# A change to a kernel

A Trainium2 kernel in Tile for eight cores. Each change is traced through the code before it is run; then its result is given, and at the end why.

## The inputs

From the reference program:

~~~python
D_MODEL = 4096
BATCH = 1
SEQ = 256
DEPTH = 1
A_KDIM = 128
A_VDIM = 128
A_WIDTH = D_MODEL // 2
A_HEADS = A_WIDTH // A_VDIM
A_KWIDTH = A_HEADS * A_KDIM
CHUNK = 64
B_HEAD_DIM = 128
B_WIDTH = D_MODEL // 2
B_HEADS = B_WIDTH // (2 * B_HEAD_DIM)
B_QK_WIDTH = B_HEADS * 2 * B_HEAD_DIM
Q_BLOCK = 128
NORM_EPS = 1e-6
SUBLN_EPS = 1e-5
NEG_INF = -1e30
kernel_name = "hgrn2_diffattn_gated_hybrid"
_drawn_inputs = setup_float32
def setup_float32(seed: int = 0) -> dict:
    key = jax.random.key(0)
    ks = jax.random.split(key, 16)
    n_in = 2 * A_KWIDTH + 2 * A_WIDTH + 2 * B_QK_WIDTH + 2 * B_WIDTH + 2 * D_MODEL
    f32 = jnp.float32
    return {
        "x": jax.random.normal(ks[0], (BATCH, SEQ, D_MODEL), f32),
        "norm_w": 1.0 + 0.02 * jax.random.normal(ks[1], (DEPTH, D_MODEL), f32),
        "w_in": jax.random.normal(ks[2], (DEPTH, D_MODEL, n_in), f32) * D_MODEL ** -0.5,
        "lower_bound_table": 1.0 + 0.1 * jax.random.normal(ks[3], (DEPTH + 1, A_KWIDTH), f32),
        "hgrn_norm_w": 1.0 + 0.02 * jax.random.normal(ks[4], (DEPTH, A_VDIM), f32),
        "lambda_q1": 0.1 * jax.random.normal(ks[5], (DEPTH, B_HEAD_DIM), f32),
        "lambda_k1": 0.1 * jax.random.normal(ks[6], (DEPTH, B_HEAD_DIM), f32),
        "lambda_q2": 0.1 * jax.random.normal(ks[7], (DEPTH, B_HEAD_DIM), f32),
        "lambda_k2": 0.1 * jax.random.normal(ks[8], (DEPTH, B_HEAD_DIM), f32),
        "subln_w": 1.0 + 0.02 * jax.random.normal(ks[9], (DEPTH, 2 * B_HEAD_DIM), f32),
        "w_branch_a": jax.random.normal(ks[10], (DEPTH, A_WIDTH, D_MODEL), f32) * A_WIDTH ** -0.5,
        "w_branch_b": jax.random.normal(ks[11], (DEPTH, B_WIDTH, D_MODEL), f32) * B_WIDTH ** -0.5,
        "w_out": jax.random.normal(ks[12], (DEPTH, D_MODEL, D_MODEL), f32) * D_MODEL ** -0.5,
        "final_w": 1.0 + 0.02 * jax.random.normal(ks[13], (D_MODEL,), f32),
    }
def setup_float32(seed=0):
    import zlib
    import numpy as np
    out = dict(_drawn_inputs(seed))
    spreads = {}
    factors = {'norm_w': 3.172,
     'hgrn_norm_w': 8.0,
     'lambda_q1': 2.817,
     'lambda_k2': 8.0,
     'subln_w': 8.0,
     'final_w': 2.882}
    for name, (base, spread) in spreads.items():
        noise = np.random.default_rng([zlib.crc32(name.encode()), seed]).standard_normal(out[name].shape)
        drawn = base * np.exp(spread * noise) if base else spread * noise
        out[name] = __import__('jax').numpy.asarray(drawn.astype(out[name].dtype))
    for name, factor in factors.items():
        out[name] = (out[name] * factor).astype(out[name].dtype)
    return out
def setup_inputs():
    return {k: jnp.asarray(v).astype(jnp.bfloat16) for k, v in setup_float32(0).items()}
~~~

## The kernel

This version passes the check below.

~~~python
import numpy as np
import concourse.bass as bass
import concourse.tile as tile
from concourse import mybir
F32 = mybir.dt.float32
BF16 = mybir.dt.bfloat16
I32 = mybir.dt.int32
ACTF = mybir.ActivationFunctionType
ALU = mybir.AluOpType
AX = mybir.AxisListType
CORES = ("core_a", "core_b", "hbm")
P = 128
KT = 32
D = 4096
LAM_INIT = 0.2
def input_shard_spec():
    return {
        "lower_bound_table": (None, CORES),
        "w_branch_a": (None, None, CORES),
        "w_branch_b": (None, None, CORES),
        "w_out": (None, None, CORES),
        "final_w": (CORES,),
    }
def _mask():
    p = np.arange(P)
    s, q = p[:, None], p[None, :]
    c = np.zeros((P, 192), np.float32)
    eye = np.eye(P, dtype=np.float32).view(np.uint32) >> 16
    c[:, 0:64] = (eye[:, 0::2] | (eye[:, 1::2] << 16)).astype(np.uint32).view(np.float32)
    c[:, 64:192] = ((s // 64 == q // 64) & (s <= q)).astype(np.float32)
    return c
def _bias():
    out = np.zeros((8, P, 384), np.float32)
    q = np.arange(P)[:, None]
    s = np.arange(P)[None, :]
    for h in range(8):
        slope = 2.0 ** (-(h + 1))
        diag = np.where(q >= s, -slope * (q - s), -1e30)
        off = -slope * (128 + q - s)
        out[h, :, 0:128] = diag
        out[h, :, 128:256] = off
        out[h, :, 256:384] = diag
    return out.reshape(8 * P, 384)
def kernel(tc, ins, outs):
    eng = mybir.EngineType
    with tc.manual_schedule(engines={eng.PE, eng.Activation, eng.DVE, eng.SP, eng.Pool}):
        _body(tc, ins, outs)
def _body(tc, ins, outs):
    nc = tc.nc
    x = ins["x"]
    w_in = ins["w_in"]
    out = outs[0]
    groups = [list(range(8))]
    mask_d = nc.inline_tensor(_mask(), name="hyb_mask")
    bias_d = nc.inline_tensor(_bias(), name="hyb_bias")
    wv = w_in[0][:, 0:16384].rearrange("(kt p) (g n) -> p kt g n", p=P, g=8)
    wgt = w_in[0][:, 16384:24576].rearrange("(kt p) (g n) -> p kt g n", p=P, g=2)
    x2 = x[0]
    xv = x2.rearrange("(t p) n -> p t n", p=P)
    const = tc.alloc_tile_pool(name="const", bufs=1)
    big = tc.alloc_tile_pool(name="big", bufs=1)
    wp = tc.alloc_tile_pool(name="wp", bufs=21)
    work = tc.alloc_tile_pool(name="work", bufs=1)
    f2p = tc.alloc_tile_pool(name="f2p", bufs=7)
    psum = tc.alloc_tile_pool(name="psum", bufs=1, space=bass.MemoryType.PSUM)
    def bank(i, shape, dtype=F32):
        return psum.tile(shape, dtype, name=f"ps{i}", tag=f"b{i}")
    wz = const.tile([P, 512], BF16, name="wz")
    nc.vector.memset(wz[:], 0.0)
    def warm(n, b):
        ps = bank(b, [P, 512])
        for _ in range(n):
            nc.tensor.matmul(ps[:], wz[:, 0:P], wz[:], start=True, stop=True, skip_group_check=True)
    xr = big.tile([P, KT, 256], BF16, name="xr", tag="xs")
    xT = big.tile([P, KT, 256], BF16, name="xT", tag="xT")
    nwr = const.tile([P, 1, KT], BF16, name="nwr")
    xgroups = [(0, 2), (2, 6), (6, 10), (10, 14), (14, 18), (18, 22), (22, 26), (26, 30), (30, 32)]
    def ldxt(eng, gi):
        a, b = xgroups[gi]
        eng.dma_start_transpose(out=xr[:, a:b, :], in_=x2[:, a * P:b * P])
    ldxt(nc.scalar, 0)
    nc.scalar.dma_start_transpose(out=nwr[:], in_=ins["norm_w"][0].rearrange("(k p) -> k p", p=P))
    pid = nc.sync.partition_id()
    w1t = []
    def ldw(kt):
        wt = wp.tile([P, 6, 256], BF16, name="w1", tag="w")
        for h in range(2):
            nc.sync.dma_start(
                out=wt[:, 3 * h:3 * h + 3, :],
                in_=wv[:, kt, 4 * h:4 * h + 3, bass.ds(pid * 256, 256)],
            )
        w1t.append(wt)
    ldw(0)
    for gi, (a, b) in enumerate(xgroups):
        for kt in range(a, b):
            if kt > 0:
                ldw(kt)
            if kt == b - (1 if gi == 0 else 2) and gi + 1 < len(xgroups):
                ldxt(nc.sync, gi + 1)
    warm(8, 0)
    nwt = const.tile([P, KT], F32, name="nwt")
    nc.vector.tensor_copy(out=nwt[:], in_=nwr[:, 0, :])
    sqa = const.tile([P, 256], F32, name="sqa")
    for gi, (a, b) in enumerate(xgroups):
        for kt in range(a, b):
            nc.vector.tensor_scalar(xT[:, kt, :], xr[:, kt, :], nwt[:, kt:kt + 1], None, ALU.mult)
        if gi == 3:
            mk = const.tile([P, 192], F32, name="mk")
            ident = mk[:, 0:64].bitcast(BF16)
            smask = mk[:, 64:192]
            nc.scalar.dma_start(out=mk[:], in_=mask_d[:, :])
            pid_a = nc.scalar.partition_id()
            lbr = const.tile([4, P], BF16, name="lbr")
            nc.scalar.dma_start(out=lbr[:], in_=ins["lower_bound_table"][:, :].rearrange("r (h p) -> (r h) p", p=P))
            hwr = const.tile([3, P], BF16, name="hwr")
            nc.scalar.dma_start(out=hwr[0:1, :], in_=ins["hgrn_norm_w"][:, :])
            nc.scalar.dma_start(out=hwr[1:3, :], in_=ins["subln_w"][0].rearrange("(h p) -> h p", p=P))
            lamr = const.tile([P, 4, P], BF16, name="lamr")
            for i, n in enumerate(["lambda_q1", "lambda_k1", "lambda_q2", "lambda_k2"]):
                nc.scalar.dma_start(out=lamr[:, i, :], in_=ins[n][0].partition_broadcast(P))
            bias = const.tile([P, 384], F32, name="bias")
            nc.scalar.dma_start(out=bias[:], in_=bias_d[bass.ds(pid_a * P, P), :])
        sqg = f2p.tile([P, 2, 256], F32, name="sqg", tag="f2")
        sqh = f2p.tile([P, 2, 256], F32, name="sqh", tag="f2") if b - a == 4 else None
        for i, q in enumerate((sqg, sqh)):
            if q is None:
                continue
            nc.scalar.activation(q[:], xr[:, a + 2 * i:a + 2 * i + 2, :], ACTF.Square)
            if gi == 0:
                nc.gpsimd.tensor_tensor(out=sqa[:], in0=q[:, 0, :], in1=q[:, 1, :], op=ALU.add)
            else:
                for j in range(2):
                    nc.gpsimd.tensor_tensor(out=sqa[:], in0=sqa[:], in1=q[:, j, :], op=ALU.add)
    acc = None
    def pass1(kt):
        w = w1t[kt]
        first, last = kt == 0, kt == KT - 1
        for g in (0, 1, 3, 4):
            for c in range(2):
                nc.tensor.matmul(
                    acc[g][:, c * 256:(c + 1) * 256], w[:, g, c * P:(c + 1) * P], xT[:, kt, :],
                    start=first and c == 0, stop=last, skip_group_check=True,
                )
        for t in range(2):
            for c in range(2):
                nc.tensor.matmul(
                    acc[(2, 5)[t]][:, c * 256:(c + 1) * 256], xT[:, kt, t * P:(t + 1) * P], w[:, 3 * c + 2, :],
                    start=first and c == 0, stop=last, skip_group_check=True,
                )
    acc = [bank(i, [P, 512]) for i in range(6)]
    for kt in range(KT - 2):
        pass1(kt)
    epsn = const.tile([P, 2], F32, name="epsn")
    nc.gpsimd.memset(epsn[:, 0:1], 1e-6)
    nc.gpsimd.memset(epsn[:, 1:2], 1e-5)
    onesf = const.tile([P, P], F32, name="onesf")
    nc.gpsimd.memset(onesf[:], 1.0)
    ones_b = const.tile([P, P], BF16, name="ones_b")
    nc.gpsimd.memset(ones_b[:], 1.0)
    scanm = const.tile([P, 512], F32, name="scanm")
    nc.gpsimd.memset(scanm[:], 1.0)
    nc.gpsimd.memset(scanm[:].rearrange("p (c n) -> p c n", n=64)[:, :, 0:1], 0.0)
    hm = const.tile([P, 2], F32, name="hm")
    nc.gpsimd.memset(hm[:], 0.0)
    nc.gpsimd.memset(hm[0:64, 0:1], 1.0)
    nc.gpsimd.memset(hm[64:128, 1:2], 1.0)
    sc = work.tile([P, 4, P], BF16, name="sc")
    nc.gpsimd.memset(sc[:], 0.0)
    sqp = bank(6, [P, 260])
    nc.tensor.matmul(sqp[:, 0:256], onesf[:], sqa[:], start=True, stop=True, skip_group_check=True)
    for t in range(2):
        nc.tensor.matmul(
            sqp[:, 256 + t:257 + t], sqa[:, t * P:(t + 1) * P], onesf[:, 0:1], start=False, stop=True, skip_group_check=True
        )
    sv = const.tile([P, 258], F32, name="sv")
    nc.scalar.activation(sv[:], sqp[:, 0:258], ACTF.Sqrt, scale=1.0 / D, bias=epsn[:, 0:1])
    rall = const.tile([P, 258], F32, name="rall")
    nc.vector.reciprocal(rall[:], sv[:])
    rbc = rall[:, 0:256]
    rstd = rall[:, 256:258]
    prm = bank(7, [P, 8], BF16)
    nc.tensor.transpose(prm[:, 0:4], lbr[:], ident[0:4, 0:4])
    nc.tensor.transpose(prm[:, 4:7], hwr[:], ident[0:3, 0:3])
    lbs = const.tile([P, 4], F32, name="lbs")
    nc.vector.tensor_copy(out=lbs[:], in_=prm[:, 0:4])
    hw = const.tile([P, 3], F32, name="hw")
    nc.vector.tensor_copy(out=hw[:, 0:1], in_=prm[:, 4:5])
    nc.vector.tensor_scalar(hw[:, 1:3], prm[:, 5:7], 1.0 - LAM_INIT, None, ALU.mult)
    dlt = const.tile([P, 2], F32, name="dlt")
    nc.vector.tensor_tensor(out=dlt[:], in0=lbs[:, 0:2], in1=lbs[:, 2:4], op=ALU.subtract)
    lb = const.tile([P, 2], F32, name="lb")
    nc.scalar.activation(lb[:], dlt[:], ACTF.Sigmoid)
    lbn = const.tile([P, 2], F32, name="lbn")
    nc.scalar.activation(lbn[:], dlt[:], ACTF.Sigmoid, scale=-1.0)
    lp = const.tile([P, 2, P], F32, name="lp")
    nc.vector.tensor_tensor(out=lp[:], in0=lamr[:, 0:4:2, :], in1=lamr[:, 1:4:2, :], op=ALU.mult)
    lsum = const.tile([P, 2], F32, name="lsum")
    nc.vector.tensor_reduce(lsum[:], lp[:], axis=AX.X, op=ALU.add)
    for kt in range(KT - 2, KT):
        pass1(kt)
    def rb2(n):
        return rbc.unsqueeze(1).to_broadcast([P, n, 256])
    def v3(ap):
        return ap.rearrange("p (c n) -> p c n", n=256)
    def ld1b(i):
        wt = wp.tile([P, 4, 2, 256], BF16, name="w1b", tag="w")
        for g in range(2):
            nc.sync.dma_start(
                out=wt[:, :, g, :], in_=wv[:, 4 * i:4 * i + 4, 3 + 4 * g, bass.ds(pid * 256, 256)]
            )
        return wt
    z = f2p.tile([P, 512], F32, name="z", tag="f2")
    nc.vector.tensor_tensor(out=v3(z[:]), in0=v3(acc[1][:]), in1=rb2(2), op=ALU.mult)
    sp = f2p.tile([P, 512], F32, name="sp", tag="f2")
    nc.scalar.activation(sp[:], z[:], ACTF.Sigmoid)
    sn = f2p.tile([P, 512], F32, name="sn", tag="f2")
    nc.scalar.activation(sn[:], z[:], ACTF.Sigmoid, scale=-1.0)
    qT = work.tile([P, 512], BF16, name="qT")
    nc.vector.tensor_tensor(out=v3(qT[:]), in0=v3(acc[3][:]), in1=rb2(2), op=ALU.mult)
    kT = work.tile([P, 512], BF16, name="kT")
    nc.vector.tensor_tensor(out=v3(kT[:]), in0=v3(acc[4][:]), in1=rb2(2), op=ALU.mult)
    lf = f2p.tile([P, 512], F32, name="lf", tag="f2")
    for h in range(2):
        nc.scalar.activation(
            lf[:, h * 256:(h + 1) * 256], sp[:, h * 256:(h + 1) * 256], ACTF.Ln,
            scale=lbn[:, h:h + 1], bias=lb[:, h:h + 1],
        )
    qf = f2p.tile([P, 512], F32, name="qf", tag="f2")
    nc.vector.tensor_tensor(out=v3(qf[:]), in0=v3(acc[0][:]), in1=rb2(2), op=ALU.mult)
    lexp = const.tile([P, 2], F32, name="lexp")
    nc.scalar.activation(lexp[:], lsum[:], ACTF.Exp)
    vN = []
    for t in range(2):
        v = work.tile([P, 512], BF16, name=f"vN{t}")
        nc.scalar.activation(v[:], acc[(2, 5)[t]][:], ACTF.Copy, scale=rstd[:, t:t + 1])
        vN.append(v)
    bc = f2p.tile([P, 512], F32, name="bc", tag="f2")
    nc.vector.tensor_tensor_scan(bc[:], scanm[:], lf[:], 0.0, ALU.mult, ALU.add)
    lam = const.tile([P, 1], F32, name="lam")
    nc.vector.scalar_tensor_tensor(
        out=lam[:], in0=lexp[:, 0:1], scalar=LAM_INIT, in1=lexp[:, 1:2], op0=ALU.add, op1=ALU.subtract
    )
    eb = work.tile([P, 512], F32, name="eb")
    nc.scalar.activation(eb[:], bc[:], ACTF.Exp)
    enb = f2p.tile([P, 512], F32, name="enb", tag="f2")
    nc.scalar.activation(enb[:], bc[:], ACTF.Exp, scale=-1.0)
    st8 = {}
    def mix_scores():
        scale = 128.0 ** -0.5
        p32 = []
        rr = work.tile([P, 8], F32, name="rr")
        sps = []
        for i in range(2):
            s_ps = bank((3, 4)[i], [P, 384])
            c = i * 256
            nc.tensor.matmul(s_ps[:, 0:128], qT[:, c:c + P], kT[:, c:c + P], start=True, stop=True, skip_group_check=True)
            nc.tensor.matmul(s_ps[:, 128:384], qT[:, c + P:c + 256], kT[:, c:c + 256], start=False, stop=True, skip_group_check=True)
            sps.append(s_ps)
        for i in range(2):
            s_sb = work.tile([P, 384], F32, name=f"ssb{i}")
            nc.vector.scalar_tensor_tensor(
                out=s_sb[:], in0=sps[i][:], scalar=scale, in1=bias[:], op0=ALU.mult, op1=ALU.add
            )
            mx = work.tile([P, 4], F32, name=f"mx{i}")
            nc.vector.tensor_reduce(mx[:, 0:1], s_sb[:, 0:128], axis=AX.X, op=ALU.max, negate=True)
            nc.vector.tensor_reduce(mx[:, 1:2], s_sb[:, 128:384], axis=AX.X, op=ALU.max, negate=True)
            pe = work.tile([P, 384], F32, name=f"pe{i}")
            nc.scalar.activation(pe[:, 0:128], s_sb[:, 0:128], ACTF.Exp, bias=mx[:, 0:1], accum_out=rr[:, 2 * i:2 * i + 1])
            nc.scalar.activation(pe[:, 128:384], s_sb[:, 128:384], ACTF.Exp, bias=mx[:, 1:2], accum_out=rr[:, 2 * i + 1:2 * i + 2])
            p32.append(pe)
        qd = work.tile([P, 512], BF16, name="qd")
        nc.vector.tensor_tensor(out=qd[:], in0=qf[:], in1=eb[:], op=ALU.mult)
        kf = sn
        for h in range(2):
            hs = slice(h * 256, (h + 1) * 256)
            nc.vector.scalar_tensor_tensor(
                out=kf[:, hs], in0=sn[:, hs], scalar=lbn[:, h:h + 1], in1=enb[:, hs], op0=ALU.mult, op1=ALU.mult
            )
        ki = work.tile([P, 512], BF16, name="ki")
        nc.gpsimd.tensor_copy(out=ki[:], in_=kf[:])
        ke = work.tile([P, 512], BF16, name="ke")
        ebl = eb[:].rearrange("p (c n) -> p c n", n=64)[:, :, 63:64]
        nc.vector.tensor_tensor(
            out=ke[:].rearrange("p (c n) -> p c n", n=64),
            in0=kf[:].rearrange("p (c n) -> p c n", n=64),
            in1=ebl.to_broadcast([P, 8, 64]),
            op=ALU.mult,
        )
        nc.vector.reciprocal(rr[:, 4:8], rr[:, 0:4])
        nc.vector.tensor_scalar(rr[:, 6:8], rr[:, 6:8], lam[:, 0:1], None, ALU.mult)
        at = work.tile([P, 384], BF16, name="at")
        for t, sl in enumerate((slice(0, 128), slice(128, 384))):
            nc.vector.tensor_scalar(p32[1][:, sl], p32[1][:, sl], rr[:, 6 + t:7 + t], None, ALU.mult)
            nc.vector.scalar_tensor_tensor(
                out=at[:, sl], in0=p32[0][:, sl], scalar=rr[:, 4 + t:5 + t], in1=p32[1][:, sl],
                op0=ALU.mult, op1=ALU.subtract,
            )
        st8.update(qd=qd, ki=ki, ke=ke, at=at)
    def mix_ke():
        ke, ki, qd = st8["ke"], st8["ki"], st8["qd"]
        keps = bank(0, [P, 4, P], BF16)
        for i in range(4):
            nc.tensor.transpose(keps[:, i, :], ke[:, i * P:(i + 1) * P], ident)
        kep = []
        for hf in range(2):
            kk = work.tile([P, 4, P], BF16, name=f"kep{hf}")
            nc.vector.tensor_scalar(kk[:], keps[:], hm[:, hf:hf + 1], None, ALU.mult)
            kep.append(kk)
        scp = bank(1, [P, 4, P])
        for i in range(4):
            nc.tensor.matmul(
                scp[:, i, :], ki[:, i * P:(i + 1) * P], qd[:, i * P:(i + 1) * P],
                start=i == 0, stop=True, skip_group_check=True,
            )
        nc.vector.copy_predicated(
            sc[:], smask.bitcast(I32).unsqueeze(1).to_broadcast([P, 4, P]), scp[:]
        )
        st8["kep"] = kep
    def mix_upd():
        kep = st8["kep"]
        upd = [bank(2, [P, 3, P]), bank(5, [P, 3, P])]
        for h in range(2):
            for n in range(3):
                i = 2 * h + n // 2
                nc.tensor.matmul(
                    upd[h][:, n, :], kep[n % 2][:, i, :], vN[n // 2][:, h * P:(h + 1) * P],
                    start=n == 0, stop=True, skip_group_check=True,
                )
        st = []
        for h in range(2):
            sf = work.tile([P, 3, P], F32, name=f"sf{h}")
            nc.vector.tensor_copy(out=sf[:, 0, :], in_=upd[h][:, 0, :])
            for n in (1, 2):
                col = h * 256 + n * 64 + 63
                nc.vector.scalar_tensor_tensor(
                    out=sf[:, n, :], in0=sf[:, n - 1, :], scalar=eb[:, col:col + 1],
                    in1=upd[h][:, n, :], op0=ALU.mult, op1=ALU.add,
                )
            sb = work.tile([P, 3, P], BF16, name=f"sb{h}")
            nc.gpsimd.tensor_copy(out=sb[:], in_=sf[:])
            st.append(sb)
        st8["st"] = st
    def mix_atp():
        at = st8["at"]
        atp = bank(3, [P, 3, P], BF16)
        for i in range(3):
            nc.tensor.transpose(atp[:, i, :], at[:, i * P:(i + 1) * P], ident)
        aT = work.tile([P, 3, P], BF16, name="aT")
        nc.scalar.copy(aT[:], atp[:])
        st8["aT"] = aT
    def mix_ob():
        aT = st8["aT"]
        ob = bank(2, [P, 512])
        first = True
        for v in range(2):
            vs = slice(256 + v * P, 256 + (v + 1) * P)
            nc.tensor.matmul(ob[:, v * 256:v * 256 + P], vN[0][:, vs], aT[:, 0, :], start=first, stop=True, skip_group_check=True)
            first = False
            nc.tensor.matmul(ob[:, v * 256 + P:v * 256 + 256], vN[0][:, vs], aT[:, 1, :], start=False, stop=False, skip_group_check=True)
            nc.tensor.matmul(ob[:, v * 256 + P:v * 256 + 256], vN[1][:, vs], aT[:, 2, :], start=False, stop=True, skip_group_check=True)
        osqb = work.tile([P, 512], BF16, name="osqb")
        nc.scalar.activation(osqb[:], ob[:], ACTF.Square)
        st8.update(ob=ob, osqb=osqb)
    def mix_oa():
        st, qd = st8["st"], st8["qd"]
        oa = bank(0, [P, 512])
        first = True
        for h in range(2):
            for t in range(2):
                c0 = h * 256 + t * P
                nc.tensor.matmul(
                    oa[:, c0:c0 + P], vN[t][:, h * P:(h + 1) * P], sc[:, 2 * h + t, :],
                    start=first, stop=False, skip_group_check=True,
                )
                first = False
                for n in (2 * t, 2 * t + 1):
                    if n == 0:
                        continue
                    c1 = h * 256 + n * 64
                    nc.tensor.matmul(
                        oa[:, c1:c1 + 64], st[h][:, n - 1, :], qd[:, c1:c1 + 64],
                        start=False, stop=True, skip_group_check=True,
                    )
        osq = work.tile([P, 512], BF16, name="osqa")
        nc.scalar.activation(osq[:], oa[:], ACTF.Square)
        st8.update(oa=oa, osq=osq)
    sil = []
    def silu_gates():
        for g in range(2):
            gz = f2p.tile([P, 512], F32, name=f"gz{g}", tag="f2")
            nc.vector.tensor_tensor(out=v3(gz[:]), in0=v3(gacc[g][:]), in1=rb2(2), op=ALU.mult)
            sg = work.tile([P, 512], F32, name=f"sg{g}")
            nc.scalar.activation(sg[:], gz[:], ACTF.Sigmoid)
            nc.gpsimd.tensor_tensor(out=sg[:], in0=sg[:], in1=gz[:], op=ALU.mult)
            sil.append(sg)
    o_loc = work.tile([P, 4, 256], BF16, name="o_loc")
    og = big.tile([P, 8, 4, 256], BF16, name="og", tag="og")
    def mix_norm():
        oa, ob, osq, osqb = (st8[k] for k in ("oa", "ob", "osq", "osqb"))
        nspb = bank(6, [P, 256])
        nc.tensor.matmul(nspb[:], ones_b[:], osqb[:, 0:256], start=True, stop=False)
        nc.tensor.matmul(nspb[:], ones_b[:], osqb[:, 256:512], start=False, stop=True)
        nsp = bank(7, [P, 512])
        nc.tensor.matmul(nsp[:], ones_b[:], osq[:], start=True, stop=True)
        rsb = work.tile([P, 256], F32, name="rsb")
        nc.scalar.activation(rsb[:], nspb[:], ACTF.Sqrt, scale=1.0 / 256, bias=epsn[:, 1:2])
        rs = f2p.tile([P, 512], F32, name="rsa", tag="f2")
        nc.scalar.activation(rs[:], nsp[:], ACTF.Sqrt, scale=1.0 / 128, bias=epsn[:, 0:1])
        nc.vector.reciprocal(rsb[:], rsb[:])
        onb = f2p.tile([P, 512], F32, name="onb", tag="f2")
        nc.vector.tensor_tensor(
            out=v3(onb[:]), in0=v3(ob[:]), in1=rsb[:].unsqueeze(1).to_broadcast([P, 2, 256]), op=ALU.mult
        )
        for v in range(2):
            nc.vector.scalar_tensor_tensor(
                out=o_loc[:, 2 + v, :], in0=onb[:, v * 256:(v + 1) * 256], scalar=hw[:, 1 + v:2 + v],
                in1=sil[1][:, v * 256:(v + 1) * 256], op0=ALU.mult, op1=ALU.mult,
            )
        nc.vector.reciprocal(rs[:], rs[:])
        on = f2p.tile([P, 512], F32, name="ona", tag="f2")
        nc.vector.tensor_tensor(out=on[:], in0=oa[:], in1=rs[:], op=ALU.mult)
        nc.vector.scalar_tensor_tensor(
            out=o_loc[:, 0:2, :], in0=v3(on[:]), scalar=hw[:, 0:1], in1=v3(sil[0][:]), op0=ALU.mult, op1=ALU.mult
        )
        with tc.collective(replica_groups=groups, shared_outs=[og[:]], sems=1) as cc:
            inc = cc.remote_dma_broadcast_einops(og[:], o_loc[:], remote_sem=cc.sems[0], repeat="R p j t -> S p R j t")
            cc.wait_inc(cc.sems[0], inc, acquire=[og[:]])
    gacc = [bank(6 + g, [P, 512]) for g in range(2)]
    events = {10: mix_scores, 20: mix_ke, 24: mix_upd, 27: mix_atp, 30: mix_ob}
    wt = None
    for kt in range(KT):
        if kt % 4 == 0:
            wt = ld1b(kt // 4)
        for g in range(2):
            for c in range(2):
                nc.tensor.matmul(
                    gacc[g][:, c * 256:(c + 1) * 256], wt[:, kt % 4, g, c * P:(c + 1) * P], xT[:, kt, :],
                    start=kt == 0 and c == 0, stop=kt == KT - 1, skip_group_check=True,
                )
        if kt in events:
            events[kt]()
    silu_gates()
    fw = const.tile([P, 512], BF16, name="fw")
    nc.scalar.dma_start(out=fw[:], in_=ins["final_w"][:].partition_broadcast(P))
    xres = const.tile([P, 2, 512], BF16, name="xres")
    nc.scalar.dma_start(out=xres[:], in_=xv[:, :, bass.ds(pid_a * 512, 512)])
    wba = ins["w_branch_a"][0].rearrange("(kt p) n -> p kt n", p=P)
    wbb = ins["w_branch_b"][0].rearrange("(kt p) n -> p kt n", p=P)
    wo = ins["w_out"][0].rearrange("(r m p) n -> p r m n", p=P, m=4)
    ggs = big.tile([P, 2, 2, 512], F32, name="ggs")
    gp = [bank(b, [P, 512]) for b in (1, 3, 4, 5)]
    gevents = {0: mix_oa, 4: mix_norm}
    for kt in range(KT):
        if kt % 2 == 0:
            wt = wp.tile([P, 2, 2, 512], BF16, name="wg", tag="w")
            for k in range(2):
                nc.sync.dma_start(out=wt[:, k, :, :], in_=wgt[:, kt + k, :, bass.ds(pid * 512, 512)])
        for t in range(2):
            for g in range(2):
                nc.tensor.matmul(
                    gp[2 * t + g][:], xT[:, kt, t * P:(t + 1) * P], wt[:, kt % 2, g, :],
                    start=kt == 0, stop=kt == KT - 1, skip_group_check=True,
                )
        if kt in gevents:
            gevents[kt]()
    for t in range(2):
        for g in range(2):
            nc.scalar.activation(ggs[:, t, g, :], gp[2 * t + g][:], ACTF.Sigmoid, scale=rstd[:, t:t + 1])
    dsq = work.tile([P, 1], F32, name="dsq")
    nc.scalar.activation(dsq[:], epsn[:, 0:1], ACTF.Sqrt)
    wb_t = []
    for wb_ in (wba, wbb):
        for q in range(4):
            wt = wp.tile([P, 4, 512], BF16, name="wb", tag="w")
            nc.sync.dma_start(out=wt[:], in_=wb_[:, 4 * q:4 * q + 4, :])
            wb_t.append(wt)
    wo_t = []
    for r in range(8):
        wt = wp.tile([P, 4, 512], BF16, name="wo", tag="w")
        nc.sync.dma_start(out=wt[:], in_=wo[:, r, :, :])
        wo_t.append(wt)
    yall = big.tile([P, 2, 8, 4, P], BF16, name="yall", tag="xs")
    yn = {}
    def branch(t, b, yp, k0, k1):
        for kt in range(k0, k1):
            nc.tensor.matmul(
                yp[:], og[:, kt // 2, 2 * b + kt % 2, t * P:(t + 1) * P], wb_t[4 * b + kt // 4][:, kt % 4, :],
                start=kt == 0, stop=kt == 15,
            )
    def branch_out(t, b, yp):
        tb = f2p.tile([P, 512], F32, name="tb", tag="f2")
        nc.vector.tensor_tensor(out=tb[:], in0=yp[:], in1=ggs[:, t, b, :], op=ALU.mult)
        if b == 0:
            yn[t] = tb
        else:
            y = work.tile([P, 512], BF16, name=f"yn{t}", tag=f"kep{t}")
            nc.vector.tensor_tensor(out=y[:], in0=tb[:], in1=yn[t][:], op=ALU.add)
            yn[t] = y
    def y_send(t, bk):
        yt = bank(bk, [P, 4, P], BF16)
        for m in range(4):
            nc.tensor.transpose(yt[:, m, :], yn[t][:, m * P:(m + 1) * P], ident)
        yl = work.tile([P, 4, P], BF16, name=f"yl{t}", tag=("ki", "ke")[t])
        nc.vector.tensor_copy(out=yl[:], in_=yt[:])
        dst = yall[:, t, :, :, :]
        with tc.collective(replica_groups=groups, shared_outs=[dst], sems=1) as cc:
            inc = cc.remote_dma_broadcast_einops(dst, yl[:], remote_sem=cc.sems[0], repeat="R p j t -> S p R j t")
            cc.wait_inc(cc.sems[0], inc, acquire=[dst])
    ya = [bank(0, [P, 512]), bank(6, [P, 512])]
    yb = [bank(2, [P, 512]), bank(7, [P, 512])]
    branch(0, 0, ya[0], 0, 16)
    branch_out(0, 0, ya[0])
    branch(0, 1, yb[0], 0, 16)
    branch_out(0, 1, yb[0])
    branch(1, 0, ya[1], 0, 7)
    y_send(0, 3)
    branch(1, 0, ya[1], 7, 16)
    branch_out(1, 0, ya[1])
    branch(1, 1, yb[1], 0, 16)
    branch_out(1, 1, yb[1])
    def project(hp, t, c0, c1, r0, r1):
        for r in range(r0, r1):
            for m in range(4):
                nc.tensor.matmul(
                    hp[:], yall[:, t, r, m, :], wo_t[r][:, m, c0:c1],
                    start=r == 0 and m == 0, stop=r == 7 and m == 3,
                )
    def pack(hp, t, c0, c1, snd, extra):
        n = c1 - c0
        hf = f2p.tile([P, n], F32, name="hf", tag="f2")
        nc.vector.tensor_tensor(out=hf[:], in0=hp[:], in1=xres[:, t, c0:c1], op=ALU.add)
        jk = f2p.tile([P, n], BF16, name="jk", tag="f2")
        nc.scalar.activation(jk[:], hf[:], ACTF.Square, accum_out=extra)
        nc.vector.tensor_tensor(out=snd.bitcast(BF16), in0=hf[:], in1=fw[:, c0:c1], op=ALU.mult)
    hall = big.tile([P, 2, 8, 258], F32, name="hall", tag="og")
    def row_scale(t, nsum):
        hg = hall[:, t, :, :]
        ts = work.tile([P, 2], F32, name=f"ts{t}")
        nc.vector.tensor_reduce(ts[:, 0:1], hg[:, :, 256:256 + nsum], axis=AX.XY, op=ALU.add)
        nc.scalar.activation(ts[:, 1:2], ts[:, 0:1], ACTF.Sqrt, scale=1.0 / D, bias=epsn[:, 0:1])
        nc.vector.reciprocal(ts[:, 1:2], ts[:, 1:2])
        return ts
    def store(t, ts, i, r0, r1):
        hv = hall[:, t, r0:r1, 0:256].bitcast(BF16)
        nc.vector.tensor_scalar(hv, hv, ts[:, 1:2], None, ALU.mult)
        e = nc.sync if i % 2 == 0 else nc.scalar
        e.dma_start(
            out=out[0][t * P:(t + 1) * P, r0 * 512:r1 * 512].rearrange("p (r n) -> p r n", n=512),
            in_=hv,
        )
    def send_parts(t, c, hook):
        snd = work.tile([P, 258], F32, name=f"snd{t}", tag=f"ssb{t}")
        sq = work.tile([P, 1], F32, name=f"sq{t}")
        dst = hall[:, t, :, :]
        h = c // 2
        pa = bank((1, 5)[t], [P, c])
        project(pa, t, 0, c, 0, 2)
        hook(0)
        project(pa, t, 0, c, 2, 8)
        pack(pa, t, 0, c, snd[:, 0:h], sq[:])
        nc.vector.tensor_copy(out=snd[:, 257:258], in_=sq[:])
        pb = bank((2, 0)[t], [P, 512 - c])
        project(pb, t, c, 512, 0, 8)
        hook(1)
        pack(pb, t, c, 512, snd[:, h:256], snd[:, 256:257])
        with tc.collective(replica_groups=groups, shared_outs=[dst], sems=1) as cc:
            i1 = cc.remote_dma_broadcast_einops(
                dst[:, :, 0:h], snd[:, 0:h], remote_sem=cc.sems[0], repeat="R p n -> S p R n"
            )
            i2 = cc.remote_dma_broadcast_einops(
                dst[:, :, h:258], snd[:, h:258], remote_sem=cc.sems[0], repeat="R p n -> S p R n"
            )
            cc.wait_inc(cc.sems[0], i1 + i2, acquire=[dst])
    tsc = {}
    def hook0(i):
        if i == 0:
            y_send(1, 4)
    def hook1(i):
        if i == 1:
            tsc[0] = row_scale(0, 2)
            store(0, tsc[0], 0, 0, 2)
            store(0, tsc[0], 1, 2, 4)
    send_parts(0, 256, hook0)
    send_parts(1, 384, hook1)
    store(0, tsc[0], 0, 4, 6)
    store(0, tsc[0], 1, 6, 8)
    tsc[1] = row_scale(1, 2)
    for i, (r0, r1) in enumerate(((0, 1), (1, 2), (2, 4), (4, 6), (6, 8))):
        store(1, tsc[1], i, r0, r1)
    for p_ in (psum, f2p, work, wp, big, const):
        p_.release()
~~~

## The check

Each version is built for the chip and then run in the instruction-level simulator with its race detector on. The run must end, and the outputs must be finite and agree with the reference within bounds. A version can fail by a data race, a semaphore race, a deadlock, NaN or inf, wrong values, a read of memory that it has not written, or a refusal by the build. The simulator fills memory that was never written with NaN and refuses most reads of bytes that still belong to an earlier tile. Tile gives a tile its slot at its first write; tiles of one tag take their slots in the order in which the code first writes them, while other ready work may be reordered; a deadlock over slots is found when the kernel is built.

## Change 1, to the kernel above

~~~diff
--- before.py
+++ after.py
@@ -73,13 +73,13 @@
             nc.tensor.matmul(ps[:], wz[:, 0:P], wz[:], start=True, stop=True, skip_group_check=True)
     xr = big.tile([P, KT, 256], BF16, name="xr", tag="xs")
     xT = big.tile([P, KT, 256], BF16, name="xT", tag="xT")
-    nwr = const.tile([P, 1, KT], BF16, name="nwr")
+    nwr = const.tile([1, D], BF16, name="nwr")
     xgroups = [(0, 2), (2, 6), (6, 10), (10, 14), (14, 18), (18, 22), (22, 26), (26, 30), (30, 32)]
     def ldxt(eng, gi):
         a, b = xgroups[gi]
         eng.dma_start_transpose(out=xr[:, a:b, :], in_=x2[:, a * P:b * P])
     ldxt(nc.scalar, 0)
-    nc.scalar.dma_start_transpose(out=nwr[:], in_=ins["norm_w"][0].rearrange("(k p) -> k p", p=P))
+    nc.gpsimd.dma_start(out=nwr[:], in_=ins["norm_w"][:, :])
     pid = nc.sync.partition_id()
     w1t = []
     def ldw(kt):
@@ -97,11 +97,22 @@
                 ldw(kt)
             if kt == b - (1 if gi == 0 else 2) and gi + 1 < len(xgroups):
                 ldxt(nc.sync, gi + 1)
-    warm(8, 0)
+    one = const.tile([1, 1], BF16, name="one")
+    nc.vector.memset(one[:], 1.0)
     nwt = const.tile([P, KT], F32, name="nwt")
-    nc.vector.tensor_copy(out=nwt[:], in_=nwr[:, 0, :])
+    nwp = bank(7, [P, KT])
+    def nw_columns(a, b):
+        for k in range(a, b):
+            nc.tensor.matmul(
+                nwp[:, k:k + 1], nwr[:, k * P:(k + 1) * P], one[:], start=k == 0, stop=True, skip_group_check=True
+            )
+        nc.vector.tensor_copy(out=nwt[:, a:b], in_=nwp[:, a:b])
+    warm(7, 0)
+    nw_columns(0, 2)
     sqa = const.tile([P, 256], F32, name="sqa")
     for gi, (a, b) in enumerate(xgroups):
+        if gi == 1:
+            nw_columns(2, KT)
         for kt in range(a, b):
             nc.vector.tensor_scalar(xT[:, kt, :], xr[:, kt, :], nwt[:, kt:kt + 1], None, ALU.mult)
         if gi == 3:
@@ -554,14 +565,14 @@
         dst = hall[:, t, :, :]
         h = c // 2
         pa = bank((1, 5)[t], [P, c])
-        project(pa, t, 0, c, 0, 2)
+        project(pa, t, 0, c, 0, 4)
         hook(0)
-        project(pa, t, 0, c, 2, 8)
+        project(pa, t, 0, c, 4, 8)
+        hook(1)
         pack(pa, t, 0, c, snd[:, 0:h], sq[:])
         nc.vector.tensor_copy(out=snd[:, 257:258], in_=sq[:])
         pb = bank((2, 0)[t], [P, 512 - c])
         project(pb, t, c, 512, 0, 8)
-        hook(1)
         pack(pb, t, c, 512, snd[:, h:256], snd[:, 256:257])
         with tc.collective(replica_groups=groups, shared_outs=[dst], sems=1) as cc:
             i1 = cc.remote_dma_broadcast_einops(
@@ -578,11 +589,10 @@
     def hook1(i):
         if i == 1:
             tsc[0] = row_scale(0, 2)
-            store(0, tsc[0], 0, 0, 2)
-            store(0, tsc[0], 1, 2, 4)
+            for q in range(3):
+                store(0, tsc[0], q, 2 * q, 2 * q + 2)
     send_parts(0, 256, hook0)
     send_parts(1, 384, hook1)
-    store(0, tsc[0], 0, 4, 6)
     store(0, tsc[0], 1, 6, 8)
     tsc[1] = row_scale(1, 2)
     for i, (r0, r1) in enumerate(((0, 1), (1, 2), (2, 4), (4, 6), (6, 8))):
~~~

### Trace

1. The diff, hunk by hunk.
 - `nwr` goes from `[P, 1, KT]` to `[1, D]` BF16 in pool `const` (bufs=1). Its load moves from a transposing DMA on the Activation queue to `nc.gpsimd.dma_start` of a `[1, 4096]` row.
 - New `one` `[1, 1]` BF16 in `const`; new PSUM tile `nwp` `[P, 32]` F32 in tag `b7`; new `nw_columns`; `warm(8, 0)` becomes `warm(7, 0)`. `nwt` is filled by two DVE copies, columns 0:2, then 2:32 at `gi == 1`.
 - `send_parts`: the project split moves from 2 to 4, and `hook(1)` moves ahead of the first `pack`.
 - `hook1`: three stores (q = 0, 1, 2) instead of two; the later `store(0, tsc[0], 0, 4, 6)` is dropped.

2. The load. `ins["norm_w"]` has shape (1, 4096), and `nwr` is `[1, 4096]` of the same dtype, so shapes agree with no cast. The Trainium skill (DMA page) lets a plain copy be issued from GpSimd. Every `nwr` read below comes after this write under the same name, so Tile makes the matmuls wait for the DMA. One fewer transpose exists, and those left are `ldxt` on Activation (group 0) and SP (the rest), whose serialisation Tile still draws. This closes.

3. Matmul values. For k = 0 the stationary operand is `nwr[:, 0:128]` (K=1, M=128), the moving one is `one` (K=1, N=1), and the output is `nwp[:, 0:1]`, 128 partitions. Output m is `norm_w[k*128+m] * 1.0`. k = 1 gives column 1, k = 17 reads 2176:2304, and k = 31 reads 3968:4096, the row's end. `xr[p, kt, :]` holds x column `kt*128+p`, so `nwt[p, kt]` has the right index. Both operands are BF16 in SBUF starting at partition 0 and the output is F32 in PSUM, so the operands are legal. The product with 1.0 is exact.

4. Written bits of bank 7. Does `start=k == 0` alone suffice? The Trainium skill (PSUM page) says the first-matmul flag clears the whole 2 KiB bank over the written quadrants, and a later matmul overwrites where the bit is clear. k = 0 clears all four quadrants and sets column 0. k = 1 finds column 1 clear and overwrites. Nothing else writes `b7` before k = 2..31, since `warm` uses `b0` and `prm = bank(7, ...)` comes later. Every column is therefore an overwrite, and `nwp[:, a:b]` is read only after its columns were written.

5. Bank conflict. The DVE copy of `nwp[:, 0:2]` and the PE write of column 2 touch one bank. Both are accesses to one tile, and Tile serialises a same-bank pair of two engines within a tensor, so k = 2 waits for the copy. The second copy waits for k = 31. `prm` takes the slot only after `nwp`'s last reader.

6. Order and deadlock at the head. PE order is: 7 warm matmuls, k = 0, 1, then k = 2..31, then `pass1`. DVE order is: memsets, copy 0:2, the group 0 scalings (`kt` 0, 1), copy 2:32, group 1. The first copy needs only PE and the DMA; k = 2 needs only the first copy. The Pool DMA precedes any `sqa` add and waits on no compute. No cycle appears. `kt` = 0, 1 use `nwt` columns 0, 1, and `kt` = 2 follows the second copy.

7. SBUF space. `nwr` occupied 64 bytes per partition; 4096 BF16 on one partition now reserve 8192 bytes on all 128, because a tile with fewer partitions still reserves its bytes on every one. Sum per partition, rounded to 32 bytes.
 - `const`: wz 1024, nwr 8192, nwt 128, one 32, sqa 1024, mk 768, lbr 256, hwr 256, lamr 1024, bias 1536, epsn 32, onesf 512, ones_b 256, scanm 2048, hm 32, sv 1056, rall 1056, lbs/hw/dlt/lb/lbn 160, lp 1024, lsum/lexp/lam 96, fw 1024, xres 2048. Total 23584.
 - `big`: xs 16384, xT 16384, tag og max(16384, 2·8·258·4 = 16512) = 16512, ggs 8192. Total 57472.
 - `wp`: 21 slots of max(3072, 4096) = 86016.
 - `f2p`: 7 × 2048 = 14336.

8. `work`: sc 1024, qT and kT 2048, vN 2048, eb 2048, rr 32, ssb 3072 (snd shares it), mx 64, pe 3072, qd 1024, ki and ke 2048 (yl shares), at 768, kep 2048 (yn shares), sf 3072, sb 1536, aT 768, osqb and osqa 2048, sg 4096, o_loc 2048, rsb 1024, dsq 32, ts 64, sq 64. Total 34048.
 Sum: 23584 + 57472 + 86016 + 34048 + 14336 = 215456 bytes. The Trainium skill (SBUF page) gives 224 KiB active less 16 KiB of descriptor scratch, about 208 KiB = 212992 bytes. The total exceeds it by 2464.

9. Is the excess real? All six pools are allocated at the top and released together in the final loop, so all of them overlap one another in time. The kernel before the change totals 215456 − 8128 − 32 = 207296, which is 5696 under the limit, consistent with its passing. The growth of 8160 is larger than that room. The rounding cannot account for 2464 bytes: the rounded tiles are a few dozen small ones losing at most 30 bytes each, and the two large ones lose 24 each. The exact size of the scratch kept by the builder is the one figure not printed in the kernel.

10. Tail hunks. In `send_parts(0)` the hook `y_send(1, 4)` now follows r = 0..3; bank `b4` was last `gp`, already read by the sigmoid, and `yn[1]` is complete. In `send_parts(1)`, `hook(1)` now runs `row_scale(0, 2)` before `pack(pa)`. It waits for the collective of t = 0, which every core issued at the end of `send_parts(0)` before any such wait, so cores do not wait in a ring.

11. Stores: q = 0, 1, 2 cover blocks 0:2, 2:4, 4:6 and the remaining one covers 6:8, so each block is scaled and stored once. `row_scale` reads columns 256:258, which the in-place scaling of 0:256 leaves alone. `pa` in bank 5 stays live until its `pack`, while `pb` uses bank 0. The `f2` allocation order is unchanged by the hook. These places close.

12. Weighing. The weight-column path, its bits, its bank and the tail reordering all hold. The fault met first is the build-time SBUF total: 215456 against 212992 bytes, caused by a one-partition row that reserves 8 KiB everywhere. It does not depend on schedule; only a smaller reserved scratch than the documented one would rescue it. The forecast is a refusal for lack of space.

Verdict before the run: the build refuses it (chance of passing: 22 in 100).

### Result

The version was refused by the build.

~~~text
ValueError: Not enough space for pool "f2p" with 14 kb per partition, max_allocated=0 in MemoryType.SB. There was 11.4375 kb per partition left
Pool allocated at kernel.py:79
~~~

## Trying a fix

Steps 7 to 9 found this. The message gives pool "f2p" 14 kb wanted and 11.4375 kb left, 2624 bytes short against step 8's 2464. The `[1, D]` row is the growth. Sharing the 8192-byte slot of `ggs`, first written long after the row's last read, suffices.

~~~diff
--- before.py
+++ after.py
@@ -74,5 +74,5 @@
     xr = big.tile([P, KT, 256], BF16, name="xr", tag="xs")
     xT = big.tile([P, KT, 256], BF16, name="xT", tag="xT")
-    nwr = const.tile([1, D], BF16, name="nwr")
+    nwr = big.tile([1, D], BF16, name="nwr", tag="ggs")
     xgroups = [(0, 2), (2, 6), (6, 10), (10, 14), (14, 18), (18, 22), (22, 26), (26, 30), (30, 32)]
     def ldxt(eng, gi):
@@ -459,5 +459,5 @@
     wbb = ins["w_branch_b"][0].rearrange("(kt p) n -> p kt n", p=P)
     wo = ins["w_out"][0].rearrange("(r m p) n -> p r m n", p=P, m=4)
-    ggs = big.tile([P, 2, 2, 512], F32, name="ggs")
+    ggs = big.tile([P, 2, 2, 512], F32, name="ggs", tag="ggs")
     gp = [bank(b, [P, 512]) for b in (1, 3, 4, 5)]
     gevents = {0: mix_oa, 4: mix_norm}
~~~

`const` loses 8192 bytes and `big` gains none, which covers the 2624 missing and leaves 5568. The sigmoid writes of `ggs` must now wait for the matmul of k = 31 on `nwr`; that matmul precedes every `pass1` in PE order, so the slot makes no cycle. What remains is a fault hidden by the refusal, in the K=1 matmuls, their PSUM copies or the earlier `hook(1)`. Steps 3 to 6, 10 and 11 make that unlikely. Chance of passing: 87 in 100.

The patched version passed the check.

The run confirms that the shared slot makes the pools fit and that the rest of the change passes with it; the patched version was not run on a chip. The patch cures the fault for the check. It gives up nothing of the change: `ggs` is first written long after the last read of `nwr`. Likely, `bufs=20` for `wp` would also do, freeing 4096 bytes for one prefetch slot; no run tried it.

## Why change 1 failed

An allocation rule decides the case: SBUF space is reserved as a byte range common to all 128 partitions, so a tile costs its bytes per partition however few partitions it uses. Before the change `[P, 1, KT]` spread the same weights over every partition, which kept the row small. In a `bufs=1` pool released only at the end, a tile with a tag of its own, placed without `offset=`, never gives its bytes to a later one.

On a chip. The build refuses this version, so no program exists and nothing reaches a chip.

The trace in hindsight. The forecast was right. Steps 7 and 8 decided it by adding the pools; step 9 rightly set growth against room. One count is false, and two figures hold only against the page's 212992. Step 8's "exceeds it by 2464" is right against that figure, but the builder's limit lies 160 lower. Step 9's "5696 under the limit" is accordingly 5536 at the builder's limit, and 8160 − 5536 gives 2624. Step 9's "a few dozen small ones" is 18 tiles losing 426 bytes; with 24 each for `sv` and `rall`, 474, so its conclusion stands. Step 9 left the exact scratch size open; the message settles the space left, though not what takes the 160. The patched version's pass bears out steps 3 to 6, 10 and 11 for the check.

To carry over. When a change turns a tile spread over 128 partitions into a one-partition row, count the row's full bytes on every partition and add up all pools alive together, leaving a margin below the documented limit.
